# A change to a kernel

A Trainium2 kernel in raw Bass. Each change is traced through the code before it is run; then its result is given, and at the end why.

## The inputs

From the reference program:

~~~python
D_MODEL = 1024
BATCH = 1
SEQ = 512
DEPTH = 2
DEC_BATCH = 8
DEC_SEQ = 8
PAST_LEN = 1024
PAGE_SIZE = 128
N_A = DEPTH // 2
N_B = DEPTH - N_A
DN_HEADS = 6
DN_DK = 128
DN_DV = 128
DN_CONV = 4
DN_CHUNK = 64
DN_QKV = DN_HEADS * (2 * DN_DK + DN_DV)
DN_WIDTH = DN_HEADS * DN_DV
SB_HEADS = 12
SB_DH = 64
SB_WIDTH = SB_HEADS * SB_DH
SB_BIAS_INIT = -9.0
Q_BLOCK = 128
N_MEM = 256
MEM_HEADS = 4
MEM_DH = 64
MEM_WIDTH = MEM_HEADS * MEM_DH
D_FF = 2816
FFN_CONV = 3
EPS = 1e-6
A_DN_COLS = DN_QKV + DN_WIDTH + 2 * DN_HEADS
A_IN_COLS = A_DN_COLS + MEM_WIDTH
A_MIX = DN_WIDTH + MEM_WIDTH
B_IN_COLS = SB_WIDTH + MEM_WIDTH
B_MIX = SB_WIDTH + MEM_WIDTH
kernel_name = "yoco_deltanet_stickbreaking_decoder_step"
~~~

The reference program's inputs, by name, type and shape:

~~~text
x_prompt: float32 [1, 512, 1024]
x_sample: float32 [8, 8, 1024]
mem_prompt: float32 [1, 256, 1024]
cache_k: float32 [80, 128, 12, 64]
cache_v: float32 [80, 128, 12, 64]
page_table: int32 [8, 8]
cache_mem_k: float32 [2, 8, 256, 4, 64]
cache_mem_v: float32 [2, 8, 256, 4, 64]
state_dn: float32 [1, 8, 6, 128, 128]
state_dn_conv: float32 [1, 8, 3, 2304]
state_ffn_conv: float32 [2, 8, 2, 5632]
norm_mix_pre: float32 [2, 1024]
norm_mix_post: float32 [2, 1024]
norm_ffn_pre: float32 [2, 1024]
norm_ffn_post: float32 [2, 1024]
w_in_a: float32 [1, 1024, 3340]
w_out_a: float32 [1, 1024, 1024]
dn_conv_w: float32 [1, 4, 2304]
dn_a_log: float32 [1, 6]
dn_dt_bias: float32 [1, 6]
dn_o_gain: float32 [1, 128]
kv_norm: float32 [1024]
w_kv: float32 [1024, 1536]
w_in_b: float32 [1, 1024, 1024]
w_out_b: float32 [1, 1024, 1024]
sb_bias: float32 [1, 12]
mem_norm: float32 [2, 1024]
w_mem_kv: float32 [2, 1024, 512]
ffn_w_up: float32 [2, 1024, 5632]
ffn_conv_w: float32 [2, 3, 5632]
ffn_conv_b: float32 [2, 5632]
ffn_w_down: float32 [2, 2816, 1024]
~~~

## The kernel

This version passes the check below. Parts that the changes do not touch are left out, as marked.

~~~python
from contextlib import ExitStack
import numpy as np
import concourse.bass as bass
from concourse import mybir
from concourse.alu_op_type import AluOpType as ALU
ACT = mybir.ActivationFunctionType
F32 = mybir.dt.float32
F32R = mybir.dt.float32r
I32 = mybir.dt.int32
AX_X = mybir.AxisListType.X
P = 128
D_MODEL = 1024
KD = D_MODEL // P
SEQ = 512
DEC_B, DEC_T = 8, 8
NS = DEC_B * DEC_T
NT = SEQ + NS
# ... lines 18 to 20 left out
DN_TAPS, FF_TAPS = 4, 3
# ... lines 22 to 26 left out
PAGES = 8
NC = PAGES + 1
QC = 2 * DEC_T
ZW = PAGES * P + NS
# ... lines 31 to 42 left out
class Steps:
    def __init__(self, sem, names):
        self.sem, self.names, self.n, self.next = sem, names, len(names), 0
    def mark(self, name):
        assert self.names[self.next % self.n] == name, (name, self.names[self.next % self.n])
        self.next += 1
        return 1
    def at(self, name, turn=0):
        return (turn + 1) * self.n + self.names.index(name) + 1
    def skip(self, eng, turn, *names):
        for name in names:
            self.mark(name)
        before = self.at(names[0], turn) - 1
        if before:
            eng.wait_ge(self.sem, before)
        eng.sem_inc(self.sem, len(names))
SETS = 6
# ... lines 60 to 62 left out
def constants():
# ... lines 64 to 71 left out
    row, col = np.arange(P)[:, None, None], np.arange(NS)[None, None, :]
    batch = np.array([[2 * block_of(k, r // 32)[0] + r % 32 // 16 for k in range(SETS)] for r in range(P)])[:, :, None]
# ... lines 74 to 80 left out
UNITS = dict(UNIT_PLAN)
# ... lines 82 to 101 left out
def build(nc, d):
    with ExitStack() as ctx:
# ... lines 104 to 107 left out
        PB = ctx.enter_context(nc.psum_tensor("PB", [P, 8, 512], F32))
        hT = sb("hT", P, KD, NT)
        at = nc.sbuf_base
# ... lines 111 to 140 left out
        pages = sb("pages", 1, DEC_B * PAGES, dt=I32)
        ones, ident = common[:, 0:P], common[:, P:2 * P]
# ... lines 143 to 146 left out
        strict8 = pconst[:, P + SEQ:P + SEQ + SETS * NS]
        pick = pconst[:, P + SEQ + SETS * NS:P + SEQ + SETS * NS + 2 * SB_H].rearrange("p (k h) -> p k h", k=2)
        CSB = P + SEQ + SETS * NS + 2 * SB_H
# ... lines 150 to 242 left out
        mask4 = small[0:NS, 44:48]
        vmask = [a[0:NS, :, :].rearrange("p h n -> p (h n)")[:, 0:512].rearrange("p (b n) -> p b n", b=4)
# ... lines 245 to 250 left out
        def steps(prefix, table):
            return {e: Steps(sem(f"{prefix}_{e}"), names.split()) for e, names in table.items()}
        def dn_table(n, sample):
# ... lines 254 to 263 left out
            if sample:
                pe += "sv0 sv1 nt0 nt1 o0 o1 sa0 sb0 sa1 sb1 os0 os1 "
                pe += " ".join(f"sa{h} sb{h}" for h in range(2, DN_H))
            else:
                pe += "vn0 vn1 o0 o1 s0 s1 os0 os1"
# ... lines 269 to 287 left out
            return dict(pe=pe, act=act, dve=dve, pool=pool)
        dn_p = steps("dn", dn_table(LEVELS, False))
        dn_s = steps("dns", dn_table(LEVELS_S, True))
# ... lines 291 to 314 left out
        def act_rstd(act, dst, b, lo, n):
            return nc.scalar.activation(dst[:, lo:lo + n], PB[:, 4 + b, 0:n], ACT.Ln, bias=epsc, scale=1.0 / D_MODEL)
# ... lines 317 to 341 left out
        def act_mem_value(act, dst, bank_):
            for t in range(2):
                last = nc.scalar.activation(dst(t), PB[:, bank_, t * P:(t + 1) * P], ACT.Copy, scale=rcm[:, t:t + 1])
# ... lines 345 to 369 left out
        def act_scaled(act, name, k, m, dst, part=None):
            g = GAINS.index(name)
            for b in range(2) if part is None else (part,):
                last = nc.scalar.activation(dst[:, k, PART[b]], PB[:, 2 * b + m, 0:HALF], ACT.Copy, scale=gains[:, g, k:k + 1])
# ... lines 374 to 407 left out
        def act_x_of(act, name, c):
            _, h, _ = PLACE[name]
            nc.scalar.activation(h[:, c, :], hT[:, c, :], ACT.Copy,
# ... lines 411 to 425 left out
        def act_pre(act, name, after, b, c):
# ... lines 427 to 430 left out
            nc.scalar.activation(h[:, c, PART[b]], hT[:, c, PART[b]], ACT.Copy,
# ... lines 432 to 504 left out
        def act_hi(act, name, i, k, first=0):
# ... lines 506 to 509 left out
            nc.scalar.activation(wparts[:, 0, k, :], ring[:, k, :], ACT.Copy).then_inc(hi_ready, 1)
# ... lines 511 to 520 left out
        def act_xhi(act, name, ready, chunks=None):
            x, h, _ = PLACE[name]
            for c in chunks or range(dict(XSPLIT)[name]):
                ready(c)
                nc.scalar.activation(h[:, hi_at(name, c), :], x[:, c, :], ACT.Copy).then_inc(xhi, 1)
        def hi_at(name, c):
            return hi_row[c] if name.startswith("down") else c
        def x_lo(eng, ops, name, chunks=None):
            x, h, lo = PLACE[name]
            for c in chunks or range(dict(XSPLIT)[name]):
# ... lines 531 to 623 left out
        def pe_split(pe, name, pairs=None, end=None, between=None):
# ... lines 625 to 631 left out
            def turn_v(i, k, first=False):
# ... lines 633 to 635 left out
                for t in range(NCH + 1):
                    m = P if t < NCH else NS
                    last = nc.tensor.transpose(PB[0:m, 6 + t // NCH, t % NCH * P:(t % NCH + 1) * P],
                                               vstage[k][:, t * P:t * P + m], ident)
# ... lines 640 to 727 left out
        def act_conv(act):
            cb, u0, wts = conv_base["in_a"], UNIT0["in_a"], dnw
            with act.Fori(0, QKV // 2) as i:
                for k in range(2):
# ... lines 732 to 736 left out
                    nc.scalar.activation(acc[:, k, 0:SEQ], rawp[:, k, 0:SEQ], ACT.Copy, scale=w)
                    nc.scalar.activation(acc[:, k, SEQ:NT].rearrange("p (b t) -> p b t", b=DEC_B), raws[:, k, :, 0:DEC_T],
                                         ACT.Copy, scale=w).then_inc(tapped, 1)
# ... lines 740 to 747 left out
        def act_ffn(act, layer, ahead):
            name = f"up{layer}"
            u0, cb, wts = UNIT0[name], conv_base[name], ffw[:, layer, :, :]
            def turn(i):
                for k in range(2):
# ... lines 753 to 757 left out
                    nc.scalar.activation(acc[:, k, 0:SEQ], rawp[:, k, 0:SEQ], ACT.Copy, scale=w)
                    nc.scalar.activation(acc[:, k, SEQ:NT].rearrange("p (b t) -> p b t", b=DEC_B), raws[:, k, :, 0:DEC_T],
                                         ACT.Copy, scale=w).then_inc(tapped, 1)
                act.wait_ge(conv_done, 2 * i + (cb + 3))
                nc.scalar.activation(gate, acc[:, 0, :], ACT.Gelu_apprx_tanh,
                                     bias=scalar_of(wts, 2 * i, FF_TAPS)).then_inc(gated, 2)
# ... lines 764 to 855 left out
        TILES = [(P, 0, NCH), (NS, NCH, NCH + 1)]
        baP = PB[:, 6, 0:(NCH + 1) * 2 * DN_H].rearrange("p (t x) -> p t x", x=2 * DN_H)
        rcP = [PB[:, 7, t * P:(t + 1) * P] for t in range(NCH)] + [PB[:, 6, P:2 * P]]
        row_factor = [PB[:, 7, 0:NCH * P:P], PB[0:NS, 6, P:P + 1]]
# ... lines 860 to 868 left out
        def pe_turn_tokens(pe):
            pe.wait_ge(ba_out, 1)
            for t in range(NCH + 1):
                m = min(P, NT - t * P)
                nc.tensor.transpose(baP[0:m, t, :], ba_rows[:, t * P:t * P + m], ident[0:2 * DN_H, 0:2 * DN_H])
                last = nc.tensor.transpose(rcP[t][0:m, :], rstd_in[:, t * P:t * P + m], ident)
# ... lines 875 to 889 left out
        def act_tokens(act):
# ... lines 891 to 899 left out
            for m, a, b in TILES:
                last = nc.scalar.activation(tX[0:m, a:b, :], tX[0:m, a:b, :], ACT.Ln, bias=onec[0:m, :])
# ... lines 902 to 973 left out
        def dn_pe(pe, s, c, before, levels, T, sample):
# ... lines 975 to 1007 left out
            def kt(g):
                wait("act", f"eg{g}")
                for h in range(3):
                    last = nc.tensor.transpose(bank(6 + g, T, P)[:, h, :], kn[:, 3 * g + h, 0:T], ident)
                last.then_inc(S_, mark(f"kt{g}"))
            def vt(g):
                wait("pool", "vst")
                wait("dve", f"lb{g}")
                for h in range(3):
                    last = nc.tensor.transpose(bank(4 + g, T, P)[:, h, :], vst[:, 3 * g + h, 0:T], ident)
                last.then_inc(S_, mark(f"vt{g}"))
            def t0(g):
                wait("dve", f"tt0{g}")
                for h in range(3):
                    last = nc.tensor.transpose(bank(2 * g, T, T)[:, h, :], TT[0:T, 3 * g + h, 0:T], ident[0:T, 0:T])
                last.then_inc(S_, mark(f"t0{g}"))
            for step, g in ((kk, 0), (kq, 0), (kk, 1), (kt, 0), (kt, 1), (kq, 1), (vt, 0), (t0, 0), (vt, 1), (t0, 1)):
                step(g)
            for l in range(1, levels):
                if l > 1:
                    wait("pool", f"bt{l}")
                for g in G:
                    if l == 1:
                        wait("pool", f"bt1_{g}")
                        wait("act", f"t0{g}")
# ... lines 1033 to 1103 left out
            for g in G:
                wait("act", f"nt{g}")
                pe.wait_ge(mem_out, NCH + 4 + g)
                for h in range(3):
                    last = nc.tensor.transpose(bank(2 + g, T, P)[:, h, :], Tm[:, 3 * g + h, T:], ident)
                last.then_inc(S_, mark(f"nt{g}"))
            for g in G:
                wait("act", f"vn{g}")
                nc.tensor.matmul(bank(4 + g, P, T), ident, heads(Tm, g, P, T), start=True, stop=False)
# ... lines 1113 to 1129 left out
        def dn_act(act, s, c, before, levels, T, sample, cols):
# ... lines 1131 to 1140 left out
            for g in G:
                f = factors[:, :, 3 * g:3 * g + 3, 0:T]
                wait("pe", f"ss{g}")
                nc.scalar.activation(f, PB[:, 2 * g:2 * g + 2, 0:3 * P].rearrange("p a (h n) -> p a h n", h=3)[:, :, :, 0:T], ACT.Ln,
                                     bias=epsc).then_inc(S_, mark(f"l{g}"))
# ... lines 1146 to 1152 left out
            for g in G:
                wait("pe", f"t0{g}")
                nc.scalar.activation(heads(Tm, g, T, T), bank(2 * g, T, T), ACT.Copy).then_inc(S_, mark(f"t0{g}"))
            for l in range(1, levels):
                for g in G:
                    wait("pe", f"m{l}_{g}")
                    nc.scalar.activation(heads(M1, g, T, T), bank(g, T, T), ACT.Copy).then_inc(S_, mark(f"m{l}_{g}"))
            if not sample:
                for g in G:
                    wait("pe", f"wt{g}")
                    nc.scalar.activation(heads(WTn, g, P, T), bank(g, P, T), ACT.Copy, scale=-1.0).then_inc(S_, mark(f"wt{g}"))
                for g in G:
                    wait("pe", f"vn{g}")
                    nc.scalar.activation(heads(vnew, g, T, P), bank(2 + g, T, P), ACT.Copy).then_inc(S_, mark(f"vn{g}"))
            else:
                for g in G:
                    wait("pe", f"wt{g}")
                    nc.scalar.activation(qdec[:, 3 * g:3 * g + 3, T:], bank(g, P, T), ACT.Copy,
                                         scale=-1.0).then_inc(S_, mark(f"wt{g}"))
                for g in G:
                    wait("pe", f"sv{g}")
                    nc.scalar.activation(heads(Tm, g), bank(4 + g), ACT.Copy).then_inc(S_, mark(f"nt{g}"))
# ... lines 1175 to 1177 left out
                for g in G:
                    wait("pe", f"nt{g}")
                    nc.scalar.activation(heads(vnew, g, T, P), bank(2 + g, T, P), ACT.Copy).then_inc(S_, mark(f"vn{g}"))
# ... lines 1181 to 1183 left out
            for g in G:
                wait("pe", f"os{g}")
                nc.scalar.activation(heads(ro, g, P, T), bank(2 + g if sample else g, P, T), ACT.Ln, bias=epsc,
# ... lines 1187 to 1190 left out
        def dn_dve(dve, s, c, before, levels, T, sample, cols, out):
# ... lines 1192 to 1215 left out
            def tt0(g):
                wait("pool", f"bt0_{g}")
                nc.vector.tensor_tensor(heads(TT, g, T, T), ident[0:T, 0:T].unsqueeze(1).to_broadcast([T, 3, T]),
# ... lines 1219 to 1222 left out
            def at(g):
                wait("pe", f"kq{g}")
                nc.vector.tensor_tensor(heads(gamT, g, T, T), bank(2 * g + 1, T, T), heads(gamT, g, T, T), ALU.mult).then_inc(S_, mark(f"at{g}"))
# ... lines 1226 to 1289 left out
        def dn_pool(pool, s, c, before, levels, T, sample, vcols):
# ... lines 1291 to 1304 left out
            a, b = six(ident[0:T, 0:T], 0)
# ... lines 1306 to 1339 left out
        def dn_run(eng, e, fn, extra, after=lambda i, value: None):
# ... lines 1341 to 1347 left out
            fn(eng, dn_s, NCH, (dn_p, NCH - 1), LEVELS_S, NS, True, *extra(NCH))
# ... lines 1349 to 1374 left out
        def pe_mem(pe, layer):
# ... lines 1376 to 1395 left out
            def turn(t):
# ... lines 1397 to 1399 left out
                for x in range(8 if t < NCH else 4):
                    last = nc.tensor.transpose(PB[:, 4 + x // 4, (x % 4) * P:(x % 4 + 1) * P],
                                               prob[t % 2][:, x // 2, (x % 2) * P:(x % 2 + 1) * P], ident)
# ... lines 1403 to 1415 left out
            def sample_mixed():
# ... lines 1417 to 1426 left out
                for x in range(4):
                    last = nc.tensor.transpose(PB[:, 6, x * P:(x + 1) * P], prob[0][:, 2 + x // 2, x % 2 * P:(x % 2 + 1) * P],
                                               ident)
# ... lines 1430 to 1447 left out
        def act_mem(act, layer):
            def exped(t):
# ... lines 1450 to 1452 left out
                for h in range(4 if t < NCH else 2):
                    src = (PB[:, 2 * (t % 2) + h // 2, (h % 2) * N_MEM:(h % 2 + 1) * N_MEM] if t < NCH
                           else PB[:, h, 0:N_MEM])
                    last = nc.scalar.activation(prob[t % 2][:, h, :], src, ACT.Exp, bias=vmax[t % 2][:, h:h + 1],
                                                accum_out=vsum[t % 2][:, h:h + 1])
                last.then_inc(m_exped, 1)
            def copied(t):
# ... lines 1460 to 1462 left out
                if t < NCH:
                    nc.scalar.activation(probT[t % 2][:, :, :], PB[:, 4:6, :].rearrange("p a (x t) -> p (a x) t", t=P),
                                         ACT.Copy).then_inc(m_copied, 1)
                else:
                    nc.scalar.activation(probT[0][:, 0:4, :], PB[:, 4, :].rearrange("p (x t) -> p x t", x=4),
                                         ACT.Copy).then_inc(m_copied, 1)
            def put(t):
                act.wait_ge(m_mixed, nth(layer, t))
                nc.scalar.activation(mixT[:, 6:8, t * P:(t + 1) * P],
                                     PB[:, 6 + t % 2, 0:2 * P].rearrange("p (f t) -> p f t", f=2), ACT.Copy).then_inc(m_out, 1)
# ... lines 1473 to 1478 left out
                if t + 2 <= NCH:
                    exped(t + 2)
            copied(NCH)
            put(NCH - 1)
            act.wait_ge(m_mixed, nth(layer, NCH))
            nc.scalar.activation(prob[0][:, 2:4, :], PB[:, 2:4, 0:N_MEM], ACT.Copy).then_inc(m_moved, 1)
            act.wait_ge(m_back, layer + 1)
            for e in range(2):
                for f in range(MEMC):
                    h = 2 * f + e
                    src = PB[64 * e:64 * e + 64, 6, :].rearrange("p (g f b x) -> p g f b x", g=2, f=MEMC, b=4)
                    last = nc.scalar.activation(
                        mixT[64 * e:64 * e + 64, 6 + f, SEQ:NT].rearrange("p (g b t) -> p g b t", g=2, b=4),
                        src[:, :, f, :, 8 * h:8 * h + 8], ACT.Copy)
            last.then_inc(m_out, 1)
        def dve_mem(dve, layer):
            def maxed(t):
                dve.wait_ge(m_scored, nth(layer, t))
                if t >= 2:
                    dve.wait_ge(m_exped, nth(layer, t - 2))
                if t < NCH:
                    nc.vector.tensor_reduce(vmax[t % 2], PB[:, 2 * (t % 2):2 * (t % 2) + 2, :].rearrange("p a (e m) -> p (a e) m", e=2),
                                            AX_X, ALU.max, negate=True).then_inc(m_maxed, 1)
                else:
                    nc.vector.tensor_reduce(vmax[0][:, 0:2], PB[:, 0:2, 0:N_MEM], AX_X, ALU.max, negate=True).then_inc(m_maxed, 1)
            def scaled(t):
                n = 4 if t < NCH else 2
                dve.wait_ge(m_exped, nth(layer, t))
                nc.vector.reciprocal(vrec[t % 2][:, 0:n], vsum[t % 2][:, 0:n]).then_inc(dv.sem, dv.inc())
                dve.wait_ge(dv.sem, dv.value)
                nc.vector.tensor_tensor(prob[t % 2][:, 0:n, :], prob[t % 2][:, 0:n, :],
                                        vrec[t % 2][:, 0:n].unsqueeze(2).to_broadcast([P, n, N_MEM]),
                                        ALU.mult).then_inc(m_scaled, 1)
            maxed(0)
            maxed(1)
            for t in range(NCH + 1):
                scaled(t)
                if t + 2 <= NCH:
                    maxed(t + 2)
        def pool_mem(pool, layer):
            if layer:
                for e in range(2):
                    nc.gpsimd.tensor_copy(qblk[64 * e:64 * e + 64, :, :, 8 * e:8 * e + 8],
                                          mixT[64 * e:64 * e + 64, 0:SBC, SEQ:NT].rearrange("p c (b t) -> p c b t", b=DEC_B))
            for h in range(4):
                e = h % 2
                last = nc.gpsimd.tensor_copy(qmblk[64 * e:64 * e + 64, h // 2, :, 8 * h:8 * h + 8],
                                             mq[64 * e:64 * e + 64, h // 2, SEQ:NT].rearrange("p (b t) -> p b t", b=DEC_B))
            last.then_inc(m_asked, 1)
            pool.wait_ge(m_asked, layer + 1)
        PAIRS = SB_H // 2
        hd = steps("hd", dict(pe="c00 c01 c02 c10 c11 c12 z0 z1 z2 z3 z4 z5 v", act="w0 w1 a0 l0 a1 l1 o",
                              dve="d00 d01 d02 d10 d11 d12 e0 e1 e2 e3 e4 e5 m0 m1 x0 x1"))
        st = steps("st", dict(pe="r t0 t1 t2 zn a0 a1", act="xw t0 t2 m y0 y1 yn xe xl o0 o1", dve="d t1 k n s c"))
        zoff = [0, 512, 896, 1152]
        zP = [xs_[:, 0:1280], xs_[:, 1280:2560], xs_[:, 2560:3840],
              mkv[:, :, :, :, :].rearrange("p l w c n -> p (l w c n)")[:, 0:1280]]
        sP = [stats[:, 0:1280], stats[:, 1280:2560]]
        col_in_bank = [0, 0, 0, 384]
        GROUPS = [(0,), (1, 3), (2,)]
        FILLS = [f"c{e}{i}" for e in range(2) for i in range(3)] + [f"z{i}" for i in range(6)] + ["v"]
        PAST = PAGES * P
        zS, sS = membuf[:, 0:ZW], membuf[:, ZW:2 * ZW]
        wT = membuf[:, 2 * ZW:2 * ZW + NC * P].rearrange("p (c r) -> p c r", c=NC)
        oS = membuf[:, 3328:3328 + 2 * P]
        qz = big[:, 12288:12288 + DEC_B * SBC * 32].rearrange("p (b f x) -> p b f x", b=DEC_B, f=SBC)
        SLOTS, GRAN = 6, 2048
        page_in = [[sem(f"{q}page_in{i}") for i in range(SLOTS)] for q in ("sp_", "pool_")]
        page_used = sem("page_used")
        q_ready, bias_ready = sem("q_ready"), sem("bias_ready")
        grans = [("k", 0, x % 2, x // 2) for x in range(4)]
        for k in range(SETS):
            if k + 1 < SETS:
                grans += [("k", k + 1, x % 2, x // 2) for x in range(4)]
            grans += [("v", k, x // 2, x % 2) for x in range(4)]
        gran_no = {g: n for n, g in enumerate(grans)}
        gran_pages = [8 if g[1] % 3 == 1 else 4 for g in grans]
        def narrow(n):
            return int(grans[n][1] % 3 == 1)
        def slot(n):
            return big[:, n % SLOTS * GRAN:(n % SLOTS + 1) * GRAN]
        def landed(n):
            return 16 * sum(gran_pages[m] for m in range(n % SLOTS, n + 1, SLOTS) if narrow(m) == narrow(n))
        def gran_cols(n, g):
            k = grans[n][1]
            if k % 3 == 1:
                return slot(n).rearrange("p (r c n) -> p r c n", r=2, c=4)[:, g // 2, :, g % 2 * P:(g % 2 + 1) * P]
            return slot(n).rearrange("p (c n) -> p c n", c=4)[:, :, g * P:(g + 1) * P]
        def fill_no(p, name):
            at = FILLS.index(name)
            if p == PAIRS - 1 and name == "v":
                at -= 6
            return 6 + 13 * p + at if p >= 0 else at - 6
        def filling(n):
            if n < 6:
                return -1, FILLS[6 + n]
            p, at = divmod(n - 6, 13)
            return p, "v" if p == PAIRS - 1 and at == 6 else FILLS[at]
        def bank_of(p, name):
            return fill_no(p, name) % 4
        def wait_bank(pe, p, name):
            n = fill_no(p, name) - 4
            if n < 0:
                return
            q, was = filling(n)
            if was == "v":
                pe.wait_ge(hd["act"].sem, hd["act"].at("o", q))
            else:
                pe.wait_ge(hd["dve"].sem, hd["dve"].at(was.replace("c", "d").replace("z", "e"), q))
# ... lines 1588 to 1592 left out
            return zP[2 * (p % 2) + e]
        halves_of = [slice(0, 64), slice(64, 128)]
        def pe_pair_z(pe, p):
            s = hd["pe"]
            for i, js in enumerate(GROUPS):
                for e in range(2):
                    wait_bank(pe, p - 1, f"z{2 * i + e}")
                for x, j in enumerate(js):
                    for e, half in enumerate(halves_of):
                        last = nc.tensor.matmul(region(bank_of(p - 1, f"z{2 * i + e}"), j), kvT[half, p, j * P:(j + 1) * P],
                                                mixT[half, p, j * P:SEQ], start=True, stop=True)
                        if x == len(js) - 1:
                            last.then_inc(s.sem, s.mark(f"z{2 * i + e}"))
        def pe_head_c(pe, p, e):
            s = hd["pe"]
            pe.wait_ge(hd["dve"].sem, hd["dve"].at(f"x{e}", p - 1))
            for i, js in enumerate(GROUPS):
                wait_bank(pe, p, f"c{e}{i}")
                for j in js:
                    r, behind = region(bank_of(p, f"c{e}{i}"), j), range(j + 1, NCH)
                    last = nc.tensor.matmul(r, suffix, zreg(sP[e], j), start=True, stop=not behind)
                    for jj in behind:
                        last = nc.tensor.matmul(r[:, (jj - j) * P:], ones, zreg(sP[e], jj), start=False, stop=jj == NCH - 1)
                last.then_inc(s.sem, s.mark(f"c{e}{i}"))
        def pe_pair_v(pe, p):
            s = hd["pe"]
            pe.wait_ge(hd["act"].sem, hd["act"].at("w1", p))
            wait_bank(pe, p, "v")
            for j in range(NCH):
                for e, half in enumerate(halves_of):
                    last = nc.tensor.matmul(PB[half, bank_of(p, "v"), j * P:SEQ], vtok[:, j, p * P + half.start:p * P + half.stop],
                                            zreg(zbuf(p, e), j), start=j == 0, stop=j == NCH - 1)
            last.then_inc(s.sem, s.mark("v"))
        def pe_set_z(pe, k):
            S = st["pe"]
            if k == 0:
                pe.wait_ge(q_ready, 1)
            for span in range(2):
                if k and span == 0:
                    pe.wait_ge(st["act"].sem, st["act"].at("t0", k - 1))
                if k and span == 1:
                    pe.wait_ge(st["dve"].sem, st["dve"].at("t1", k - 1))
                for bb in range(2):
                    n = gran_no["k", k, bb, span]
                    pe.wait_ge(page_in[narrow(n)][n % SLOTS], landed(n))
                    for g in range(4):
                        pair, f = block_of(k, g)
                        last = nc.tensor.matmul(PB[32 * g:32 * g + 32, 4 + span, :].rearrange("p (c n) -> p c n", c=4),
                                                qz[:, 2 * pair + bb, f, :], gran_cols(n, g), start=bb == 0, stop=bb == 1)
                    last.then_inc(page_used, 1)
            if k:
                pe.wait_ge(st["act"].sem, st["act"].at("t2", k - 1))
            for g in range(4):
                pair, f = block_of(k, g)
                last = nc.tensor.matmul(PB[32 * g:32 * g + 32, 7, 0:NS],
                                        qblk[:, f, 2 * pair:2 * pair + 2, :].rearrange("p b x -> p (b x)"),
                                        kvT[:, f, SEQ:NT], start=True, stop=True)
            last.then_inc(S.sem, S.mark("zn"))
        def pe_set_r(pe, k):
            S = st["pe"]
            pe.wait_ge(st["act"].sem, st["act"].at("o1", k))
            for bb in range(2):
                last = nc.tensor.transpose(PB[:, 6, (2 + bb) * P:(3 + bb) * P], oS[:, bb * P:(bb + 1) * P], ident)
            last.then_inc(S.sem, S.mark("r"))
        def pe_set_t(pe, k):
            S = st["pe"]
            pe.wait_ge(st["act"].sem, st["act"].at("xw", k))
            for u in range(2):
                for c in range(4):
                    last = nc.tensor.transpose(PB[:, 4 + u, c * P:(c + 1) * P], zS[:, (4 * u + c) * P:(4 * u + c + 1) * P],
                                               ident)
                last.then_inc(S.sem, S.mark(f"t{u}"))
            nc.tensor.transpose(PB[0:NS, 7, 0:P], zS[:, PAST:ZW], ident).then_inc(S.sem, S.mark("t2"))
        def pe_set_a(pe, k, bb):
            S = st["pe"]
            if bb == 0:
                pe.wait_ge(st["dve"].sem, st["dve"].at("t1", k))
                pe.wait_ge(st["act"].sem, st["act"].at("m", k))
            else:
                pe.wait_ge(st["act"].sem, st["act"].at("yn", k))
            for span in range(2):
                n = gran_no["v", k, bb, span]
                pe.wait_ge(page_in[narrow(n)][n % SLOTS], landed(n))
                for c in range(4):
                    for g in range(4):
                        last = nc.tensor.matmul(PB[32 * g:32 * g + 32, 6 + bb, 0:P], wT[:, 4 * span + c, 32 * g:32 * g + 32],
                                                gran_cols(n, g)[:, c, :], start=span == 0 and c == 0, stop=False)
                last.then_inc(page_used, 1)
            for g in range(4):
                f = block_of(k, g)[1]
                last = nc.tensor.matmul(PB[32 * g:32 * g + 32, 6 + bb, 0:P], wT[0:NS, PAGES, 32 * g:32 * g + 32],
                                        vnew64[0:NS, f * P:(f + 1) * P], start=False, stop=True)
            last.then_inc(S.sem, S.mark(f"a{bb}"))
        def pe_sb(pe):
            hd["pe"].skip(pe, -1, "c00", "c01", "c02", "c10", "c11", "c12")
            st["pe"].skip(pe, -1, "r", "t0", "t1", "t2")
            pe_set_z(pe, 0)
            pe_pair_z(pe, 0)
            hd["pe"].skip(pe, -1, "v")
            st["pe"].skip(pe, -1, "a0", "a1")
# ... lines 1693 to 1713 stand in the diff
            s = hd["act"]
            act.wait_ge(hd["dve"].sem, hd["dve"].at(f"d{e}2", p))
            nc.scalar.activation(zbuf(p, e), zbuf(p, e), ACT.Exp).then_inc(s.sem, s.mark(f"w{e}"))
        def act_head_s(act, p, e):
            s = hd["act"]
            act.wait_ge(hd["dve"].sem, hd["dve"].at(f"m{e}", p - 1))
            nc.scalar.activation(sP[e], sP[e], ACT.Exp).then_inc(s.sem, s.mark(f"a{e}"))
            act.wait_ge(s.sem, s.at(f"a{e}", p - 1))
            nc.scalar.activation(sP[e], sP[e], ACT.Ln, bias=onec).then_inc(s.sem, s.mark(f"l{e}"))
        def act_pair_o(act, p):
            s = hd["act"]
            act.wait_ge(hd["pe"].sem, hd["pe"].at("v", p))
            nc.scalar.activation(mixT[:, p, 0:SEQ], PB[:, bank_of(p, "v"), :], ACT.Copy).then_inc(s.sem, s.mark("o"))
        def act_set_t(act, k):
            S = st["act"]
            act.wait_ge(st["pe"].sem, st["pe"].at("t0", k))
            nc.scalar.activation(wT[:, 0:4, :], PB[:, 4, :].rearrange("p (c r) -> p c r", c=4),
                                 ACT.Copy).then_inc(S.sem, S.mark("t0"))
            act.wait_ge(st["pe"].sem, st["pe"].at("t2", k))
            nc.scalar.activation(wT[0:NS, PAGES, :], PB[0:NS, 7, 0:P], ACT.Copy).then_inc(S.sem, S.mark("t2"))
        def act_set_m(act, k):
            S = st["act"]
            act.wait_ge(st["pe"].sem, st["pe"].at("r", k + 1))
            pair, f0 = block_of(k, 0)
            for e in range(2):
                half = slice(64 * e, 64 * e + 64)
                for bb in range(2):
                    x = 16 * bb + 8 * e
                    src = PB[half, 6, (2 + bb) * P:(3 + bb) * P]
                    if k % 3 == 1:
                        dst = mixT[half, f0:f0 + 2, SEQ:NT].rearrange("p f (r b t) -> p r b f t", b=2, t=DEC_T)[
                            :, pair:pair + 2, bb, :, :]
                        src = src.rearrange("p (r f x) -> p r f x", r=2, x=32)[:, :, :, x:x + DEC_T]
                    else:
                        dst = mixT[half, 0:4, SEQ + (2 * pair + bb) * DEC_T:SEQ + (2 * pair + bb + 1) * DEC_T]
                        src = src.rearrange("p (f x) -> p f x", x=32)[:, :, x:x + DEC_T]
                    last = nc.scalar.activation(dst, src, ACT.Copy)
            last.then_inc(S.sem, S.mark("m"))
        def act_set_y(act, k):
            S = st["act"]
            bias = sbias[:, k % 3 % 2:k % 3 % 2 + 1]
            for span in range(2):
                act.wait_ge(page_used, gran_no["k", k, 1, span] + 1)
                nc.scalar.activation(zS[:, 512 * span:512 * span + 512], PB[:, 4 + span, :], ACT.Identity,
                                     bias=bias).then_inc(S.sem, S.mark(f"y{span}"))
            act.wait_ge(st["pe"].sem, st["pe"].at("zn", k - 1))
            nc.scalar.activation(zS[:, PAST:ZW], PB[:, 7, 0:NS], ACT.Identity, bias=bias).then_inc(S.sem, S.mark("yn"))
        def act_set_s(act, k):
            S = st["act"]
            act.wait_ge(st["dve"].sem, st["dve"].at("n", k - 1))
            nc.scalar.activation(sS, sS, ACT.Exp).then_inc(S.sem, S.mark("xe"))
            act.wait_ge(S.sem, S.at("xe", k - 1))
            nc.scalar.activation(sS, sS, ACT.Ln, bias=onec).then_inc(S.sem, S.mark("xl"))
        def act_set_w(act, k):
            S = st["act"]
            act.wait_ge(st["dve"].sem, st["dve"].at("d", k))
            nc.scalar.activation(zS, zS, ACT.Exp).then_inc(S.sem, S.mark("xw"))
        def act_set_o(act, k, bb):
            S = st["act"]
            act.wait_ge(st["pe"].sem, st["pe"].at(f"a{bb}", k))
            nc.scalar.activation(oS[:, bb * P:(bb + 1) * P], PB[:, 6 + bb, 0:P], ACT.Copy).then_inc(S.sem, S.mark(f"o{bb}"))
        def act_sb(act):
            hd["act"].skip(act, -1, "w0", "w1")
            st["act"].skip(act, -1, "xw", "t0", "t2", "m")
            act.wait_ge(bias_ready, 1)
            act_set_y(act, 0)
            act_set_s(act, 0)
            act_head_s(act, 0, 0)
            act_head_s(act, 0, 1)
            hd["act"].skip(act, -1, "o")
            st["act"].skip(act, -1, "o0", "o1")
            for p in range(PAIRS):
                more = p + 1 < PAIRS
                if p == 0:
# ... lines 1788 to 1796 stand in the diff
                else:
                    st["act"].skip(act, 0, "m")
                if more:
                    act_head_s(act, p + 1, 0)
                    act_set_y(act, p + 1)
                    act_head_s(act, p + 1, 1)
                    act_set_s(act, p + 1)
                else:
# ... lines 1805 to 1811 stand in the diff
        def dve_head_d(dve, p, e):
            s = hd["dve"]
            for i, js in enumerate(GROUPS):
                dve.wait_ge(hd["pe"].sem, hd["pe"].at(f"c{e}{i}", p))
                for j in js:
                    z = zreg(zbuf(p, e), j)
                    last = nc.vector.tensor_tensor(z, z, region(bank_of(p, f"c{e}{i}"), j), ALU.subtract)
                last.then_inc(s.sem, s.mark(f"d{e}{i}"))
        def dve_pair_z(dve, p):
            s = hd["dve"]
            if p >= 2:
                dve.wait_ge(hd["pe"].sem, hd["pe"].at("v", p - 2))
            if p == 1:
                dve.wait_ge(stored, 2 * 16)
            for i, js in enumerate(GROUPS):
                for e in range(2):
                    dve.wait_ge(hd["pe"].sem, hd["pe"].at(f"z{2 * i + e}", p - 1))
                    h = 2 * p + e
                    for j in js:
                        last = nc.vector.scalar_tensor_tensor(out=zreg(zbuf(p, e), j), in0=region(bank_of(p - 1, f"z{2 * i + e}"), j),
                                                              scalar=biash[:, h:h + 1], in1=strict[:, 0:SEQ - j * P],
                                                              op0=ALU.add, op1=ALU.add)
                    last.then_inc(s.sem, s.mark(f"e{2 * i + e}"))
        def dve_head_m(dve, p, e):
            s = hd["dve"]
            dve.wait_ge(s.sem, s.at(f"e{4 + e}", p - 1))
            nc.vector.tensor_scalar(sP[e], zbuf(p, e), 40.0, None, ALU.min).then_inc(s.sem, s.mark(f"m{e}"))
        def dve_head_s(dve, p, e):
            s = hd["dve"]
            dve.wait_ge(hd["act"].sem, hd["act"].at(f"l{e}", p - 1))
            nc.vector.tensor_tensor(sP[e], sP[e], zbuf(p, e), ALU.max).then_inc(s.sem, s.mark(f"x{e}"))
        def dve_set_t(dve, k):
            S = st["dve"]
            dve.wait_ge(st["pe"].sem, st["pe"].at("t1", k))
            nc.vector.tensor_copy(wT[:, 4:8, :], PB[:, 5, :].rearrange("p (c r) -> p c r", c=4)).then_inc(S.sem, S.mark("t1"))
        def dve_set_k(dve, k):
            S = st["dve"]
            dve.wait_ge(st["act"].sem, st["act"].at("yn", k - 1))
            nc.vector.tensor_tensor(zS[:, PAST:ZW], zS[:, PAST:ZW], strict8[:, k * NS:(k + 1) * NS],
                                    ALU.add).then_inc(S.sem, S.mark("k"))
            dve.wait_ge(S.sem, S.at("k", k - 1))
            nc.vector.tensor_scalar(sS, zS, 40.0, None, ALU.min).then_inc(S.sem, S.mark("n"))
        def dve_set_s(dve, k):
            S = st["dve"]
            dve.wait_ge(st["act"].sem, st["act"].at("xl", k - 1))
            nc.vector.tensor_tensor(sS, sS, zS, ALU.max).then_inc(S.sem, S.mark("s"))
        def dve_set_c(dve, k):
            S = st["dve"]
            dve.wait_ge(S.sem, S.at("s", k - 1))
            back = sS[:, ::-1]
            nc.vector.tensor_tensor_scan(back, back, back, 0.0, ALU.add, ALU.max).then_inc(S.sem, S.mark("c"))
        def dve_set_d(dve, k):
            S = st["dve"]
            dve.wait_ge(S.sem, S.at("c", k - 1))
            nc.vector.tensor_tensor(zS, zS, sS, ALU.subtract).then_inc(S.sem, S.mark("d"))
        def dve_sb(dve):
# ... lines 1868 to 1871 left out
            hd["dve"].skip(dve, -1, "d00", "d01", "d02", "d10", "d11", "d12")
            st["dve"].skip(dve, -1, "d", "t1")
# ... lines 1874 to 1882 left out
            for p in range(PAIRS):
# ... lines 1884 to 1888 left out
                if p + 1 < PAIRS:
# ... lines 1890 to 1897 left out
        def page_loader(eng):
# ... lines 1899 to 1901 left out
            def keep_pages(*pairs):
                for at in [a for a in page_at if a // (2 * PAGES) not in pairs]:
                    del page_at[at]
                for pair in pairs:
                    for at in range(2 * pair * PAGES, 2 * (pair + 1) * PAGES):
                        if at not in page_at:
                            page_at[at] = page_number(at)
            def page_loads(n):
# ... lines 1910 to 1916 left out
                for x in range(gran_pages[n]):
                    at = (2 * (pair + x // 4) + bb) * PAGES + 4 * span + x % 4
# ... lines 1919 to 1944 left out
        def dve_v(dve, u):
# ... lines 1946 to 1948 left out
            nc.vector.tensor_copy(vnew64[0:NS, col], PB[0:NS, 7, 0:P]).then_inc(v_read, 1)
# ... lines 1950 to 1981 left out
        def _(pe):
# ... lines 1983 to 1988 left out
            for t in range(2):
                last = nc.tensor.transpose(PB[:, 6, t * P:(t + 1) * P], rstd[:, t * P:(t + 1) * P], ident)
# ... lines 1991 to 2012 left out
        def _(act):
# ... lines 2014 to 2036 left out
            for layer in range(2):
                if layer:
# ... lines 2039 to 2042 left out
                    act.wait_ge(hd["act"].sem, hd["act"].at("o", PAIRS - 1))
                    act.wait_ge(st["act"].sem, st["act"].at("m", SETS))
# ... lines 2045 to 2050 left out
                def gated_chunk(c):
                    y0 = 1 + conv_base[f"up{layer}"] // 2
                    act.wait_ge(y_ready, y0 + (c + 1 if c < 18 else FF))
# ... lines 2054 to 2161 left out
        def _(sp):
# ... lines 2163 to 2250 left out
            sp.dma_start(d["o_vs"], vnew64[0:NS, :]).then_inc(kv_stored, 16)
# ... lines 2252 to 2277 left out
def kernel(**inputs):
# ... lines 2279 to 2309 left out
    arrays = {
        "xT": A(np.concatenate([x["x_prompt"].reshape(SEQ, -1), x["x_sample"].reshape(NS, -1)]).T.reshape(nu, P, NT)),
# ... lines 2312 to 2331 left out
    outs = {"o_y": (nu, P, NT), "o_dns_p": (P, DN_H, P), "o_dns_s": (DN_H, P, DEC_B, P),
            "o_dnconv": (P, QKV * (DEC_B + 1) * (DN_TAPS - 1)), "o_ffconv": (2, P, 2 * FF * (DEC_B + 1) * (FF_TAPS - 1)),
            "o_k": (P, SBC, NT), "o_v": (P, NCH, SBC * P), "o_vs": (NS, SBC * P), "o_mkv": (P, 2 * 2 * 2 * N_MEM)}
# ... lines 2335 to 2357 left out
~~~

## The check

Each version is built for the chip and then run in the instruction-level simulator with its race detector on. The run must end, and the outputs must be finite and agree with the reference within bounds. A version can fail by a data race, a semaphore race, a deadlock, NaN or inf, wrong values, a read of memory that it has not written, or a refusal by the build. The simulator fills memory that was never written with NaN and refuses most reads of bytes that still belong to an earlier tile.

## Change 1, to the kernel above

~~~diff
--- before.py
+++ after.py
@@ -1693,21 +1693,25 @@
             for p in range(PAIRS):
                 pe_head_c(pe, p, 0)
                 if p:
+                    pe_set_a(pe, p - 1, 0)
+                pe_head_c(pe, p, 1)
+                if p:
                     pe_set_a(pe, p - 1, 1)
-                pe_head_c(pe, p, 1)
+                if p + 1 < PAIRS:
+                    pe_pair_z(pe, p + 1)
+                else:
+                    hd["pe"].skip(pe, p, "z0", "z1", "z2", "z3", "z4", "z5")
                 if p:
                     pe_set_r(pe, p - 1)
                 else:
                     st["pe"].skip(pe, 0, "r")
                 pe_set_t(pe, p)
+                pe_pair_v(pe, p)
                 if p + 1 < PAIRS:
-                    pe_pair_z(pe, p + 1)
                     pe_set_z(pe, p + 1)
                 else:
-                    hd["pe"].skip(pe, p, "z0", "z1", "z2", "z3", "z4", "z5")
                     st["pe"].skip(pe, p, "zn")
-                pe_pair_v(pe, p)
-                pe_set_a(pe, p, 0)
+            pe_set_a(pe, SETS - 1, 0)
             pe_set_a(pe, SETS - 1, 1)
             pe_set_r(pe, SETS - 1)
         def act_head_w(act, p, e):
@@ -1788,9 +1792,11 @@
                     act_set_w(act, 0)
                 act_head_w(act, p, 0)
                 if p:
+                    act_set_o(act, p - 1, 0)
+                act_head_w(act, p, 1)
+                if p:
                     act_set_o(act, p - 1, 1)
                     act_set_w(act, p)
-                act_head_w(act, p, 1)
                 act_set_t(act, p)
                 if p:
                     act_set_m(act, p - 1)
@@ -1805,7 +1811,7 @@
                     hd["act"].skip(act, p, "a0", "l0", "a1", "l1")
                     st["act"].skip(act, p, "y0", "y1", "yn", "xe", "xl")
                 act_pair_o(act, p)
-                act_set_o(act, p, 0)
+            act_set_o(act, SETS - 1, 0)
             act_set_o(act, SETS - 1, 1)
             st["act"].skip(act, SETS, "xw", "t0", "t2")
             act_set_m(act, SETS - 1)
~~~

### Trace

1. Hunks in order.
- `pe_sb`: `pe_set_a(p-1, 0)` moves from the end of turn p-1 to turn p, between the two `pe_head_c` calls. `pe_set_a(p-1, 1)` moves behind `pe_head_c(pe, p, 1)`. `pe_pair_z(p+1)` moves ahead of `pe_set_r` and `pe_set_t`. `pe_pair_v(p)` moves between `pe_set_t` and `pe_set_z`. Banks 0-3 (hd), 4-7 (st).
- `act_sb`, first part: `act_set_o(p-1, 0)` comes after `act_head_w(p, 0)`. `act_head_w(p, 1)` now precedes o1 and `act_set_w(p)`.
- `act_sb`, end: o0 leaves the turn and set 5's o0 is done after the loop. The DVE program is untouched.

2. Build-time `mark` order. st PE names are r t0 t1 t2 zn a0 a1. Turn 0 gives r (skipped), t0 t1 t2, zn; turn 1 begins a0 a1, then r. Turn 5 skips zn and the tail gives a0 a1 r. hd PE gives c00..c12, z0..z5, v every turn. st ACT: xw t0 t2 m y0 y1 yn xe xl, then o0 o1 in the next turn ahead of xw. hd ACT: w0 w1 a0 l0 a1 l1 o. No assertion fires.

3. Do moved a0/o0 race on wT or banks 6/7? `pe_set_a(0,0)` runs in turn 1 before `pe_set_t(1)`. ACT and DVE rewrite wT only after waits on t0(1) and t1(1), later increments of PE matmul-class work, which the Trainium skill says complete in program order. Bank 6 is reused by r only after `at("o1", k)`. a0(k) waits `at("m", k)`, the read of the earlier r. a1(k) waits `at("yn", k)`, the read of bank 7. These close.

4. Do the page slots change order? Use remains k(k+1) spans, then v(k) bb 0, then bb 1. The final a0(5), a1(5) follow k(5). `gran_no` agrees, so `page_used` counts agree.

5. ACT against PE in turn 1: w0(1) needs d02(1), from c0x(1), before a0(0) in PE. o0(0) needs a0(0), issued next. w1(1) needs d12(1), from c1x(1). o1(0) needs a1(0). r(0) needs o1(0). No cycle among these two queues.

6. `pe_pair_z(pe, 1)` in turn 0, ahead of `pe_set_t(0)`. `wait_bank(pe, 0, "z0")`: fill 6+0+6=12, minus 4 is 8, `filling(8)` = (0, "c02"), so it waits d02(0). z1 waits d10(0), z2 d11(0), z3 d12(0). z4: fill 16, minus 4 is 12, `filling(12)` = (0, "z0"); "z0" becomes "e0", so PE waits `hd["dve"].at("e0", 0)`. z5 likewise waits e1(0).

7. Who increments e0 of turn 0? `dve_pair_z(dve, 1)`, whose own wait is `at(f"z{2 * i + e}", p - 1)`, that is z0(0), already posted by PE. So PE cannot leave `pe_pair_z(1)` until DVE enters `dve_pair_z(1)`.

8. Can DVE enter it? `dve_set_t(dve, 0)` waits `st["pe"].at("t1", 0)`, and t1(0) is now issued behind `pe_pair_z(1)` on the in-order PE queue. The question is whether `dve_set_t(p)` stands ahead of `dve_pair_z(p+1)`. The loop body of `dve_sb` is left out except its guard `if p + 1 < PAIRS:` with five hidden lines above it and eight below.

9. What the printed lines constrain: `Steps.mark` for st DVE demands d t1 k, so t1(p) must precede k(p+1), which exists only for p+1 < 6. t1(5) is also needed, since `pe_set_a(5,0)` waits it. One unconditional `dve_set_t(dve, p)` above the guard meets both. Eight lines under the guard match pair_z, two head_m, set_k, two head_s, set_s, set_c. Placing set_t behind pair_z would need a second call for set 5. The text is not visible, so this stays an inference, though a strong one.

10. Under that order, turn 0: PE issues c00..c12, z0..z3, then holds at z4 for e0(0). DVE has finished d12(0) and holds at t1(0). ACT finishes w0(0), w1(0) and holds in `act_set_t(0)` for t0(0), also behind `pe_pair_z(1)`. ACT cannot release either queue. Before the change t0 t1 t2 preceded the z fills, so DVE passed set_t first.

11. Is `pe_pair_v(0)` at its new place harmful? It waits w1(0), and its bank waits e2(0) (fill 18-4=14, z2). With DVE free of the cycle this would be met; `act_pair_o` follows `act_set_y(p+1)`, and `pe_set_z` is behind v without waiting on o. No separate fault.

12. The ranking has one candidate: the PE/DVE cycle z4 → e0 → t1 → z4 in turn 0, certain on every schedule if set_t precedes pair_z on DVE. No race or value fault appeared elsewhere. The forecast is a hang, with the remaining doubt on the hidden DVE order.

Verdict before the run: it deadlocks (chance of passing: 25 in 100).

### Result

The version deadlocked.

~~~text
DeadlockException: Deadlock detected!
simulate(): machine quiescent with 8 timeline(s) still parked — deadlock:
  Core 0: PE waits for DVE, DVE waits for PE.
  The program has branches, so an instruction said to be still to come may never run.
  Core 0: PE is stuck at I-4022 (EventSemaphore, just before kernel.py:1602): hd_dve (Sem191) is 22 and must be >= 23. DVE I-9998 (TensorScalarPtr, kernel.py:1837) would add 1, but comes 2 instructions after I-9995, where DVE is stuck; 79 more instructions would add to it.
  Core 0: DVE is stuck at I-9995 (TensorCopy, kernel.py:1852): st_pe (Sem192) is 7 and must be >= 10. PE I-4026 (EventSemaphore, just before kernel.py:1662) would add 1, but comes 3 instructions after I-4022, where PE is stuck; 42 more instructions would add to it.
  Core 0: ACT is stuck at I-7435 (Activation, kernel.py:1734): st_pe (Sem192) is 7 and must be >= 9. PE I-4026 (EventSemaphore, just before kernel.py:1662) would add 1, but comes 3 instructions after I-4022, where PE is stuck; 42 more instructions would add to it.
  Core 0: PL is stuck at I-11377 (DMACopy, kernel.py:1925): page_used (Sem207) is 4 and must be >= 11. PE I-4052 (Matmult, kernel.py:1640) would add 1, but comes 26 instructions after I-4022, where PE is stuck; 43 more instructions would add to it.
  Core 0: SP is stuck at I-12240 (DMACopy, kernel.py:1925): page_used (Sem207) is 4 and must be >= 5. PE I-4052 (Matmult, kernel.py:1640) would add 1, but comes 26 instructions after I-4022, where PE is stuck; 43 more
~~~

## Trying a fix

Step 10 found it: PE's `hd_dve` 22 against 23 lacks e0(0); DVE's `st_pe` 7 against 10 lacks t1(0). ACT, PL and SP, whose line is cut, wait behind PE. `pe_set_t(p)` must precede `pe_pair_z(p + 1)`; reordering PE leaves the moved a0, a1 and v alone.

~~~diff
--- before.py
+++ after.py
@@ -1698,8 +1698,4 @@
                 if p:
                     pe_set_a(pe, p - 1, 1)
-                if p + 1 < PAIRS:
-                    pe_pair_z(pe, p + 1)
-                else:
-                    hd["pe"].skip(pe, p, "z0", "z1", "z2", "z3", "z4", "z5")
                 if p:
                     pe_set_r(pe, p - 1)
@@ -1707,4 +1703,8 @@
                     st["pe"].skip(pe, 0, "r")
                 pe_set_t(pe, p)
+                if p + 1 < PAIRS:
+                    pe_pair_z(pe, p + 1)
+                else:
+                    hd["pe"].skip(pe, p, "z0", "z1", "z2", "z3", "z4", "z5")
                 pe_pair_v(pe, p)
                 if p + 1 < PAIRS:
~~~

PE posts t1 before z4 can wait for e0, so DVE can pass `dve_set_t` and enter `dve_pair_z`. The `hd` and `st` mark orders stay intact, and `pe_pair_v` still follows z2, whose e2 frees its bank. The remaining risk is the left-out DVE order around the moved a0 and a1, or a race that the deadlock hid. The printed waits close every dependence traced, so a pass is likely. Chance of passing: 86 in 100.

The patched version passed the check.

The pass confirms that issuing t1 ahead of the z fills ends the deadlock; the patched version was not run on a chip. The patch is a cure, but it gives up the early z0 to z3. The forecast's "must precede" is too strict: only z4 and z5 wait for DVE work that comes behind its wait for t1. Splitting `pe_pair_z` around `pe_set_t`, with z4 and z5 behind it, could keep z0 to z3 early; that was not run, and it rests on the left-out DVE loop. The forecast's "z2, whose e2 frees its bank" fails for the last pair, which waits d02.

## Why change 1 failed

A wait on an in-order queue must not depend, through another queue, on work placed behind it. The rule comes from the code's waits. Before the change, `pe_set_t` ahead of `pe_pair_z` protected the same bank wait. A chip would hang too (not run): the Trainium skill names unsatisfiable semaphore waits as a cause of hangs, and matmuls on PE and instructions on the Vector engine start in program order.

The trace in hindsight. The trace's verdict was right, by the real cause; steps 6 to 8 and 10 decided it. One step is incomplete: step 7 says of `dve_pair_z(dve, 1)` "whose own wait is `at(f"z{2 * i + e}", p - 1)`", but that call also has `dve.wait_ge(stored, 2 * 16)`; DVE stopped before reaching it, so the finding stands. Step 9 rested on the left-out body of `dve_sb` and said so; the message confirms that `dve_set_t` comes ahead of the e0 work. The work that steps 3, 4, 5 and 11 pass as sound was not reached in the failing run. The patched version ran it to the end and showed no fault there, with `pe_pair_z` in its patched place.

To carry over. When work is moved earlier on one in-order queue, find which increment each of its waits needs; for rotating PSUM banks, compute which earlier fill each bank wait names. Then check that the queue that posts the increment does not first need, directly or through another queue, a step that the move has pushed behind the wait.
